# A change to a kernel

A Trainium2 kernel in Tile. Each change is traced through the code before it is run; then its result is given, and at the end why.

## The inputs

From the reference program:

~~~python
D_MODEL = 1024
BATCH = 1
SEQ = 512
DEPTH = 1
DEC_BATCH = 8
DEC_SEQ = 1
PAST_LEN = 2048
PAGE_SIZE = 128
N_HEADS = 16
HEAD_DIM = D_MODEL // N_HEADS
N_KV_HEADS = 4
GROUP = N_HEADS // N_KV_HEADS
KV_W = N_KV_HEADS * HEAD_DIM
D_CONV = D_MODEL
CONV_WIDTH = 31
D_FF = 4 * D_MODEL
CMP_STRIDE = 16
CMP_LEN = 2 * CMP_STRIDE
SLC_BLOCK = 64
SLC_RATIO = SLC_BLOCK // CMP_STRIDE
N_SEL = 16
WINDOW = 512
NSA_Q_BLOCK = 16
EPS = 1e-6
IN_SIZES = (2 * D_CONV, N_HEADS * HEAD_DIM) + (KV_W,) * 6 + (3 * N_HEADS, D_MODEL, D_MODEL)
IN_OFFSETS = tuple(int(v) for v in np.cumsum(IN_SIZES)[:-1])
D_IN = sum(IN_SIZES)
F32 = jnp.float32
kernel_name = "hybrid_conformer_nsa_decode_step"
~~~

The reference program's inputs, by name, type and shape:

~~~text
x_prompt: float32 [1, 512, 1024]
x_sample: float32 [8, 1, 1024]
cache_cmp_kv: float32 [1, 160, 128, 2, 4, 64]
cache_slc_kv: float32 [1, 160, 128, 2, 4, 64]
state_win_kv: float32 [1, 8, 512, 2, 4, 64]
state_conv: float32 [1, 8, 30, 1024]
page_table: int32 [8, 16]
ln1_g: float32 [1, 1024]
w_in: float32 [1, 1024, 6704]
cmp_pos: float32 [1, 32, 2, 64]
cmp_w: float32 [1, 32, 2]
cmp_w1: float32 [1, 2, 64, 64]
cmp_w2: float32 [1, 2, 64, 64]
conv_w: float32 [1, 31, 1024]
conv_b: float32 [1, 1024]
conv_ln_g: float32 [1, 1024]
conv_ln_b: float32 [1, 1024]
w_conv_pw: float32 [1, 1024, 1024]
w_out: float32 [1, 1024, 1024]
ln2_g: float32 [1, 1024]
w_up: float32 [1, 1024, 4096]
w_down: float32 [1, 4096, 1024]
lnf_g: float32 [1024]
~~~

## The kernel

This version passes the check below. Parts that the changes do not touch are left out, as marked.

~~~python
from contextlib import ExitStack, nullcontext
import numpy as np
import concourse.bass as bass
import concourse.tile as tile
from concourse import mybir
from concourse.bass import ds
from concourse._compat import with_exitstack
F32 = mybir.dt.float32
F32R = mybir.dt.float32r
I32 = mybir.dt.int32
AF = mybir.ActivationFunctionType
OP = mybir.AluOpType
AX = mybir.AxisListType
PSUM = bass.MemoryType.PSUM
P = 128
NP_ = 512
NB = 8
T = NP_ + NB
HT = T // 2
D = 1024
KD = D // P
NH = 16
NKV = 4
HD = 64
CW = 31
FF = 4096
EPS = 1e-6
FILL = 3000
KTS_B, SG_B, UY_B = 2, 4, 10
SC_D = (0, 1, 2, 3)
PS1 = {"psd": 2, "pss": 2, "pst": 3, "pso": 1}
PS2 = {"psd": 3, "psx": 3, "psy": 2}
PS3 = {"psd": 4, "pst": 4}
PP_B, DH_B, TQ_B, PT_B, BM_B = 2, 1, 1, 2, 1
SORDER = (8, 9, 0, 1, 2, 3, 4, 5, 6, 7)
RT_E = lambda nc: nc.gpsimd
PRI_C, PRI_S = 2000, 500
W_P, W_D, W_S, W_D2, W_C = 72, 60, 90, 24, 64
BIG = 1e30
FLOOR = 1e25
QS = -(HD ** -0.5)
C_U = 0
C_Q = 2048
C_KC, C_VC, C_KS, C_VS, C_KW, C_VW = (3072 + 256 * i for i in range(6))
C_NG = 4608
C_GC = 4656
C_GA = 5680
def shape_constants():
    f = np.float32
    c = {}
    c["ident"] = np.eye(P, dtype=f)
    p = np.arange(P)
    dist = p[:, None] + 384 - np.arange(512)[None, :]
    c["dbase"] = np.where(dist >= 0, dist, BIG).astype(f)
    t = (np.arange(4)[:, None] * P + p[None, :]).T
    dist = t[:, :, None] - (16 * np.arange(32) + 31)[None, None, :]
    c["dcmp"] = np.where(dist >= 0, dist, BIG).astype(f)
    slopes = np.power(f(2.0), (-8.0 * np.arange(1, NH + 1, dtype=f) / NH).astype(f)).astype(f)
    c["slope"] = np.broadcast_to(slopes, (P, NH)).copy()
    past = 2048
    m = np.arange(P)
    sm = slopes[m % NH][:, None, None]
    p_ = np.arange(P)[None, None, :]
# ... lines 64 to 74 left out
    c["scb"] = np.tile(scb, (4, 1)).astype(f)
# ... lines 76 to 85 left out
    c["iof"] = np.concatenate([(p % 8 * 4)[:, None] + np.arange(4)[None, :], p[:, None] // 8 == np.arange(16)[None, :]],
                              axis=1).astype(f)
    return c
@with_exitstack
def hybrid_layer(ctx: ExitStack, tc: tile.TileContext, I, C, O):
# ... lines 91 to 101 left out
    kv_tok = lambda a: a[0, 0].rearrange("(t p) j h d -> p t j h d", p=P)
    act, dve, pool, pe = nc.scalar, nc.vector, nc.gpsimd, nc.tensor
    def f32(ap):
        return ap.bitcast(F32)
    def area(name, bufs=1, side="left"):
        st = ExitStack()
        return st, st.enter_context(tc.tile_pool(name=name, bufs=bufs, side=side, reuse_waits="tile"))
    consts = ctx.enter_context(tc.tile_pool(name="consts", bufs=1))
    keep_s, keep = area("keep")
    wt_s, wts = area("wts", bufs=2)
# ... lines 112 to 114 left out
    PS = {}
    def phase(name, bufs):
        if PS:
            PS["st"].close()
        PS["st"] = ctx.enter_context(ExitStack())
        PS["p"] = PS["st"].enter_context(tc.tile_pool(name=name, bufs=1, space=PSUM, reuse_waits="tile"))
        PS["n"] = bufs
    def pstile(shape, name, tag):
        return PS["p"].tile(shape, F32, name=name, tag=tag, bufs=PS["n"][tag])
    def psd(name="psd"):
        return pstile([P, HT], name, "psd")
    def pss(shape, name="pss"):
        return pstile(shape, name, "pss")
    def pst(shape, name="pst"):
        return pstile(shape, name, "pst")
    def pso(shape, name="pso"):
        return pstile(shape, name, "pso")
    def psx(shape, name="psx"):
        return pstile(shape, name, "psx")
    def psy(shape, name="psy"):
        return pstile(shape, name, "psy")
    phase("ps1", PS1)
    def const(shape, name, dt=F32):
        return consts.tile(shape, dt, name=name)
    def hold(shape, name, dt=F32):
        return keep.tile(shape, dt, name=name)
    ini, init = area("init")
    def once(shape, name, dt=F32):
        return init.tile(shape, dt, name=name)
    def bcast(ap, n):
        return bass.AP(tensor=ap.tensor, offset=ap.offset, ap=[[0, P], [1, n]])
    def newton(r, v, tmp):
        dve.tensor_mul(tmp, r, r)
        dve.tensor_mul(tmp, tmp, v)
        dve.tensor_scalar(tmp, tmp, -0.5, 1.5, op0=OP.mult, op1=OP.add)
        dve.tensor_mul(r, r, tmp)
    xts = []
# ... lines 152 to 163 left out
    ones = const([P, P], "ones")
    pool.memset(ones, 1.0 / D)
    pti = once([P, NB, 16], "pti", I32)
    nc.scalar.dma_start(pti.rearrange("p b a -> p (b a)"), bcast(I["page_table"], 16 * NB))
# ... lines 168 to 172 left out
    vr = once([40, P], "vr")
    wc = const([P, 32, 2], "wc")
    wp = once([32, 2], "wp")
    pos2 = once([32, 2, 2, HD], "pos2")
    w1bd = const([P, 2, P], "w1bd")
    w2r = once([P, 2, P], "w2r")
    pool.memset(w1bd, 0.0)
    pool.memset(w2r, 0.0)
    w2bd = const([P, 2, P], "w2bd")
    cwr = once([CW, D], "cwr")
    slope = plp.tile([P, NH], F32, name="slope")
    dbase = plp.tile([P, 512], F32, name="dbase")
    dcmp = plp.tile([P, 4, 32], F32, name="dcmp")
# ... lines 186 to 190 left out
    def small_loads():
        nc.sync.dma_start(wc, bcast(I["cmp_w"], 64).rearrange("p (w j) -> p w j", j=2))
        nc.sync.dma_start(wp, I["cmp_w"][0])
        for r in range(2):
# ... lines 195 to 220 left out
    def gather(cache, b, q, g):
        pool.indirect_dma_start(out=g.rearrange("p r f -> p (r f)"), out_offset=None, in_=cache,
                                in_offset=bass.IndirectOffsetOnAxis(ap=gix[:, b, q:q + 1], axis=0))
# ... lines 224 to 227 left out
    def norm1():
        def stats(js):
# ... lines 230 to 241 left out
            newton(rs[:, 0, c], rs[:, 1, c], rs[:, 2, c])
        def scale(j):
            n = P if j < 4 else NB
            dve.scalar_tensor_tensor(xts[j][:n], xts[j][:n], rs[:n, 0, j:j + 1], g1b[:n], op0=OP.mult, op1=OP.mult)
        def turn(j):
            n = P if j < 4 else NB
            for kk in range(2):
                ps = pst([P, 4, P])
                for k in range(4):
                    c = (4 * kk + k) * P
                    pe.transpose(ps[:, k, :n], xts[j][:n, c:c + P], ident[:n, :n])
                oh = hH[:, 4 * kk:4 * kk + 4, P * j:P * j + n]
                act.copy(oh, ps[:, :, :n])
                last = dve.tensor_sub(hL[:, 4 * kk:4 * kk + 4, P * j:P * j + n], ps[:, :, :n], f32(oh))
            return last
        stats((0, 1, 2))
        scale(0)
        scale(1)
        turn(0)
        scale(2)
        turn(1)
        stats((3, 4))
        turn(2)
        scale(3)
        scale(4)
        turn(3)
        last = turn(4)
        dve.tensor_tensor(pta, pti, iof[:, None, 4:].to_broadcast([P, NB, 16]), op=OP.mult)
        dve.tensor_reduce(ptf, pta, axis=AX.X, op=OP.add)
        for b in range(NB):
            dve.scalar_tensor_tensor(gix[:, b], ptf[:, b:b + 1].to_broadcast([P, 4]), 32.0, iof[:, :4], op0=OP.mult, op1=OP.add)
        return last
    hH = hp.tile([P, KD, T], F32R, name="hH", tag="H")
    hL = hp.tile([P, KD, T], F32R, name="hL", tag="L")
    early = {}
    def wfetch(w, pieces, r0=0):
        raw = wts.tile([P, KD, P], F32, name="wraw")
        o = 0
        for c, n in pieces:
            nc.sync.dma_start(raw[:, :, o:o + n], w[r0:r0 + D, c:c + n].rearrange("(k p) c -> p k c", p=P))
            o += n
        return raw
    def wload(w, pieces, r0=0, low=pool):
        raw = early.pop(pieces[0][0], None) or wfetch(w, pieces, r0)
        o = sum(n for c, n in pieces)
        wh = wts.tile([P, KD, P], F32R, name="wh")
        wl = wts.tile([P, KD, P], F32R, name="wl")
        act.copy(wh[:, :, :o], raw[:, :, :o])
        low.tensor_tensor(wl[:, :, :o], raw[:, :, :o], f32(wh[:, :, :o]), op=OP.subtract)
        return wh, wl
    def dense(wh, wl, aH, aL, evac, n=P):
        for hf in range(2):
            ps = psd()
            c = HT * hf
            for k in range(KD):
                pe.matmul(ps[:n], wh[:, k, :n], aH[:, k, c:c + HT], start=(k == 0), stop=False)
                pe.matmul(ps[:n], wh[:, k, :n], aL[:, k, c:c + HT], start=False, stop=False)
                pe.matmul(ps[:n], wl[:, k, :n], aH[:, k, c:c + HT], start=False, stop=(k == KD - 1))
            evac(hf, c, ps)
    def pcols(hf):
        return (0, HT) if hf == 0 else (HT, NP_ - HT)
    Qz = hold([P, 2, NB, 32], "Qz")
    pool.memset(Qz, 0.0)
    KX = hold([P, 2, 16], "KX")
    news = hold([NB, 2, 512], "news")
    gtok = hold([P, 4, 48], "gtok")
    gs16 = hold([32, 3, NB], "gs16")
    gbh = hold([P, 2], "gbh")
    pool.memset(gbh, 0.0)
    ckD = plp.tile([P, NKV, 2, 32], F32R, name="ckD")
    VcD = plp.tile([32, NKV, P], F32R, name="VcD")
    compK = plp.tile([P, 2, NB, P], F32, name="compK")
# ... lines 314 to 318 left out
    def temp(name):
        return temps.tile([P, T], F32, name=name, tag="temp")
    def cmp_kv(ap):
        kvc = qk("kvc")
        kvs = ap.tile([P, 4, NB], F32, name="kvs")
        for f in range(4):
            wh, wl = wload(w_in, [((C_KC, C_VC)[f // 2] + P * (f % 2), P)])
            def ev(hf, c, ps):
                p0, n = pcols(hf)
                act.copy(kvc[:, f, p0:p0 + n], ps[:, :n])
                if hf == 1:
                    dve.tensor_copy(kvs[:, f], ps[:, n:])
            dense(wh, wl, hH, hL, ev)
            yield
        for t in range(5):
            n = P if t < 4 else NB
            ps = pst([P, 4, P])
            for f in range(4):
                pe.transpose(ps[:n, f, :], kvc[:, f, P * t:P * t + P] if t < 4 else kvs[:, f], ident)
            tok = temp("tok")[:, :NP_]
            act.copy(tok[:n], ps[:n].rearrange("p f c -> p (f c)"))
            if t < 4:
                nc.sync.dma_start(o_cmp_p[0, 0, P * t:P * t + P].rearrange("t j h d -> t (j h d)"), tok)
            else:
                nc.sync.dma_start(o_cmp_s[0, :, 0].rearrange("b j h d -> b (j h d)"), tok[:NB])
        yield
        pf = ap.tile([P, 2, 2, 2, 32], F32, name="pf")
        for j in range(2):
            for s in range(2):
                for h in range(2):
                    v = kvc[:, 2 * j + h, :NP_].rearrange("p (c w) -> p c w", w=16)
                    tmp = temp("ptmp")[:, :NP_].rearrange("p (c w) -> p c w", w=16)
                    dve.tensor_tensor(tmp, v, wc[:, 16 * s:16 * s + 16, j][:, None, :].to_broadcast([P, 32, 16]),
                                      op=OP.mult)
                    dve.tensor_reduce(pf[:, s, j, h], tmp, axis=AX.X, op=OP.add)
        for j in range(2):
            dve.tensor_scalar(pf[:, 0, j], pf[:, 0, j], pev[:, j:j + 1], None, op0=OP.add)
        a = pf[:, 0].rearrange("p j h c -> p (j h) c")
        b_ = pf[:, 1].rearrange("p j h c -> p (j h) c")
# ... lines 358 to 360 left out
        hid = ap.tile([P, 2, 64], F32, name="hidp")
        for j in range(2):
            pe.matmul(ps[:, j], w1bd[:, j], pf[:, 0, j].rearrange("p h c -> p (h c)"), start=True, stop=True)
        act.activation(hid, ps, AF.Tanh, scale=0.5)
        dve.scalar_tensor_tensor(hid, hid, 1.0, ps, op0=OP.add, op1=OP.mult)
        ps = pst([P, 2, 32])
        pe.matmul(ps.rearrange("p h c -> p (h c)"), w2bd[:, 0], hid[:, 0], start=True, stop=True)
        for s in range(2):
            for d in range(2):
                act.copy(ckD[64 * d:64 * d + 64, s:4:2, 0], ps[64 * s:64 * s + 64])
                dve.tensor_sub(ckD[64 * d:64 * d + 64, s:4:2, 1], ps[64 * s:64 * s + 64],
                               f32(ckD[64 * d:64 * d + 64, s:4:2, 0]))
        ps = pst([32, 2, P])
        for h in range(2):
            pe.matmul(ps[:, h], hid[:, 1, 32 * h:32 * h + 32], w2bd[:, 1], start=True, stop=True)
        pv = ps.rearrange("p h (s f) -> p (h s) f", s=2)
        act.copy(VcD[:, :, :HD], pv)
        dve.tensor_sub(VcD[:, :, HD:], pv, f32(VcD[:, :, :HD]))
        yield
    def ngates():
        wh, wl = wload(w_in, [(C_NG, 48)])
        ngT = temp("ngT")
        def ev(hf, c, ps):
            act.activation(ngT[:48, c:c + HT], ps[:48], AF.Tanh, scale=0.5)
        dense(wh, wl, hH, hL, ev, n=48)
        dve.tensor_scalar(ngT[:48], ngT[:48], 0.5, 0.5, op0=OP.mult, op1=OP.add)
        ps = pst([P, 4, 48])
        for t in range(4):
            pe.transpose(ps[:, t], ngT[:48, P * t:P * t + P], ident[:48, :48])
        act.copy(gtok, ps)
        for r in range(3):
            for d in range(2):
                nc.sync.dma_start(gs16[16 * d:16 * d + 16, r], ngT[16 * r:16 * r + 16, NP_:])
        for b in range(NB):
            nc.sync.dma_start(gbh[32 * (b % 4):32 * (b % 4) + 16, b // 4:b // 4 + 1], ngT[0:16, NP_ + b:NP_ + b + 1])
        yield
    QC, KV = {}, {}
    def project(g):
        t4 = qk("qkv")
        qc, kv = t4[:, :2], t4[:, 2:]
        kt, vtok = kv[:, 0], kv[:, 1, :NP_].rearrange("p (t r d) -> p t r d", t=4, r=2)
        half, s_ = divmod(g, 2)
        for t in range(2):
            wh, wl = wload(w_in, [(C_Q + 256 * g + P * t, P)])
            def ev(hf, c, ps):
                act.activation(qc[:, t, c:c + HT], ps, AF.Copy, scale=QS)
                if hf == 1:
                    for s in range(2):
                        act.copy(Qz[64 * s_:64 * s_ + 64, half, :, 4 * g + 2 * t + s], qc[64 * s:64 * s + 64, t, NP_:])
            dense(wh, wl, hH, hL, ev)
            yield
        for j in range(2):
            wh, wl = wload(w_in, [((C_KS, C_VS)[j] + 64 * g, 64), ((C_KW, C_VW)[j] + 64 * g, 64)])
            if j == 1:
                kt = temp("kt")
            dense(wh, wl, hH, hL, lambda hf, c, ps: act.copy(kt[:, c:c + HT], ps))
            if j == 0:
                dve.tensor_copy(KX[64 * s_:64 * s_ + 64, half, 0:8], kt[0:64, NP_:])
            yield
            ps = pst([P, 4, P])
            for t in range(4):
                pe.transpose(ps[:, t], kt[:, P * t:P * t + P], ident)
            tok = vtok if j == 1 else temp("tok")[:, :NP_].rearrange("p (t r d) -> p t r d", t=4, r=2)
            act.copy(tok.rearrange("p t r d -> p t (r d)"), ps)
            for r, o in enumerate((o_slc_p, o_win_p)):
                nc.sync.dma_start(kv_tok(o)[:, :, j, g], tok[:, :, r])
            ps = pst([NB, P])
            pe.transpose(ps, kt[:, NP_:], ident)
            for r in range(2):
                dve.tensor_copy(news[:, r, 256 * j + 64 * g:256 * j + 64 * g + 64], ps[:, 64 * r:64 * r + 64])
            if j == 1:
                QC[g], KV[g] = qc, kv
            yield
    def attend(g, ap):
        while g not in QC:
            yield
        rt = ap.tile([P, 8, NP_], F32R, name="rt")
        vt = ap.tile([P, 4, 2, P], F32R, name="vt")
        qc, kv = QC[g], KV[g]
        vtok = kv[:, 1, :NP_].rearrange("p (t r d) -> p t r d", t=4, r=2)
        for r in range(2):
            a = 64 * r
            act.copy(rt[a:a + 64, 4 + 2 * r], kv[a:a + 64, 0, :NP_])
            dve.tensor_sub(rt[a:a + 64, 5 + 2 * r], kv[a:a + 64, 0, :NP_], f32(rt[a:a + 64, 4 + 2 * r]))
        nc.sync.dma_start(f32(rt[64:128, 4:6]), f32(rt[0:64, 4:6]))
        nc.sync.dma_start(f32(rt[0:64, 6:8]), f32(rt[64:128, 6:8]))
        for hh in range(4):
            a, o = 64 * (hh % 2), 64 - 64 * (hh % 2)
            act.copy(rt[a:a + 64, hh], qc[a:a + 64, hh // 2, :NP_])
            RT_E(nc).tensor_tensor(rt[o:o + 64, hh], qc[a:a + 64, hh // 2, :NP_], f32(rt[a:a + 64, hh]), op=OP.subtract)
        act.copy(vt[:, :, :, :HD], vtok)
        RT_E(nc).tensor_tensor(vt[:, :, :, HD:], vtok, f32(vt[:, :, :, :HD]), op=OP.subtract)
        yield
        for hh in range(4):
            h = 4 * g + hh
            dh = ap.tile([P, 512], F32, name="dh", bufs=DH_B)
            dc = ap.tile([P, 4, 32], F32, name="dc", bufs=2)
            pool.tensor_scalar(dh, dbase, slope[:, h:h + 1], 1.0, op0=OP.mult, op1=OP.mult)
            pool.tensor_scalar(dc, dcmp, slope[:, h:h + 1], 1.0, op0=OP.mult, op1=OP.mult)
            po = pso([P, 512])
            for r in range(-1, 2):
                st = ap.tile([P, 3, 4], F32, name="st", bufs=4)
                mn, sm, rr = st[:, 0], st[:, 1], st[:, 2]
                if r < 0:
                    pc = ap.tile([P, 4, 32], F32, name="pc", bufs=2)
                    psc = pss([P, 4, 32])
                    ph = [pc[:, i] for i in range(4)]
                else:
                    pp = ap.tile([P, 1280], F32, name="pp", bufs=PP_B)
                    ph = [pp[:, 64 * i * (i + 1):64 * (i + 1) * (i + 2)] for i in range(4)]
                for i in range(4):
                    nk = P * (i + 1)
                    q = rt[:, hh, P * i:P * i + P]
                    if r >= 0 and i != 1:
                        pb = pss([P, 512])
                    ps = psc[:, i] if r < 0 else pb[:, P:P + nk] if i == 1 else pb[:, :nk]
                    for l in range(2):
                        k = ckD[:, g, l] if r < 0 else rt[:, 4 + 2 * r + l, :nk]
                        pe.matmul(ps, q, k, start=(l == 0), stop=(l == 1))
                    bias = dc[:, i] if r < 0 else dh[:, 384 - P * i:512]
                    dve.tensor_tensor_reduce(out=ph[i], in0=ps, in1=bias, scale=1.0, scalar=FLOOR, op0=OP.add, op1=OP.min,
                                             accum_out=mn[:, i:i + 1])
                    act.activation(ph[i], ph[i], AF.Exp, scale=-1.0, bias=mn[:, i:i + 1], accum_out=sm[:, i:i + 1])
                    if r >= 0:
                        yield
# ... lines 486 to 488 left out
                for i in range(4):
                    if i in SC_D:
                        dve.tensor_scalar(ph[i], ph[i], rr[:, i:i + 1], None, op0=OP.mult)
                    else:
                        pool.tensor_scalar(ph[i], ph[i], rr[:, i:i + 1], 1.0, op0=OP.mult, op1=OP.mult)
                for js in ((0,), (1,), (2, 3)) if r >= 0 else ((0,),):
                    n = P if r >= 0 else 32
                    ps = pst([P, 512])
                    off, o = {}, 0
                    for j in js:
                        off[j] = o
                        for i in range(j, 4):
                            pe.transpose(ps[:n, o:o + P], ph[i][:, P * j:P * j + n], ident)
                            o += P
                    pt = ap.tile([P, 2, 512], F32R, name="pt", bufs=PT_B)
                    act.copy(pt[:n, 0, :o], ps[:n, :o])
                    dve.tensor_sub(pt[:n, 1, :o], ps[:n, :o], f32(pt[:n, 0, :o]))
                    for j in js:
                        v = vt[:, j, r] if r >= 0 else VcD[:, g]
                        for l in range(2):
                            pe.matmul(po[:, P * j:], v, pt[:n, l, off[j]:off[j] + P * (4 - j)], start=(r < 0 and l == 0),
                                      stop=(r == 1 and j == 3 and l == 1), skip_group_check=True)
                    yield
            oc = ap.tile([P, NP_], F32, name="oc", bufs=2)
            a = 64 * (hh % 2)
            act.copy(oc[a:a + 64], po[64 - a:128 - a])
            dve.tensor_add(attnT[a:a + 64, 2 * g + hh // 2, :NP_], po[a:a + 64], oc[a:a + 64])
            yield
    def pool_cache(pp):
        for b in range(NB):
            pl = pp.tile([P, 4, P], F32, name="pl")
            for _ in range(1):
                acc = pp.tile([P, 2, 2, 256], F32, name="acc")
                for q in range(4):
                    g = pp.tile([P, 4, 512], F32, name="cg", bufs=2)
                    gather(cache_c, b, q, g)
                    for r in range(4):
                        for s in range(2):
                            for j in range(2):
                                w = 16 * s + 4 * q + r
                                x = g[:, r, 256 * j:256 * j + 256]
                                if q == 0 and r == 0:
                                    dve.tensor_scalar(acc[:, s, j], x, wc[:, w, j:j + 1], None, op0=OP.mult)
                                else:
                                    dve.scalar_tensor_tensor(acc[:, s, j], x, wc[:, w, j:j + 1], acc[:, s, j],
                                                             op0=OP.mult, op1=OP.add)
                    yield
                ps = pst([P, 4, P])
                for f in range(4):
                    pe.transpose(ps[:, f], acc[:, 0].rearrange("p j f -> p (j f)")[:, P * f:P * f + P], ident)
                for j in range(2):
                    act.activation(pl[:, 2 * j:2 * j + 2], ps[:, 2 * j:2 * j + 2], AF.Identity, bias=pev[:, j:j + 1])
                ps = pst([P, 4, P])
                for f in range(4):
                    pe.transpose(ps[:, f], acc[:, 1].rearrange("p j f -> p (j f)")[:, P * f:P * f + P], ident)
                dve.tensor_add(pl[:, :, :127], pl[:, :, :127], ps[:, :, 1:])
                yield
            for j in range(2):
                for h in range(2):
                    ps = pst([P, P])
                    pe.matmul(ps, w1bd[:, j], pl[:, 2 * j + h], start=True, stop=True)
                    hid = pp.tile([P, P], F32, name="hidc", bufs=2)
                    act.activation(hid, ps, AF.Tanh, scale=0.5)
                    dve.scalar_tensor_tensor(hid, hid, 1.0, ps, op0=OP.add, op1=OP.mult)
                    ps = pst([P, P])
                    if j == 0:
                        pe.matmul(ps, w2bd[:, 0], hid, start=True, stop=True)
                        act.copy(compK[:, h, b], ps)
                    else:
                        pe.matmul(ps, hid, w2bd[:, 1], start=True, stop=True)
                        act.copy(compV[:, b, P * h:P * h + P], ps)
                    yield
    def sample_cmp(bp):
        bt = lambda shape, name: bp.tile(shape, F32, name=name)
# ... lines 563 to 578 left out
        for u in range(2):
            dve.tensor_tensor_reduce(out=pc[:, u], in0=ps[:, u], in1=scb, scale=1.0, scalar=FLOOR, op0=OP.add, op1=OP.min,
                                     accum_out=sv[:, u, 0:1])
            act.activation(pc[:, u], pc[:, u], AF.Exp, scale=-1.0, bias=sv[:, u, 0:1], accum_out=sv[:, u, 1:2])
        dve.tensor_scalar(sv[:, :, 1:2], sv[:, :, 1:2], 1e-30, None, op0=OP.max)
        dve.reciprocal(sv[:, :, 2:3], sv[:, :, 1:2])
# ... lines 585 to 597 left out
        dve.tensor_add(sc[:, 0], sc[:, 0], at(6))
        dve.scalar_tensor_tensor(sc[:, 1], sc[:, 0], 2.0, at(3), op0=OP.mult, op1=OP.add)
        dve.tensor_add(sc[:, 1], sc[:, 1], at(7))
        a = sc[:, 1][:, None, :].to_broadcast([32, 30, 30])
# ... lines 602 to 605 left out
        dve.tensor_add(gt, gt, eq)
        dve.tensor_reduce(sc[:, 0], gt, axis=AX.X, op=OP.add)
        m32 = bt([32, 32], "m32")
        dve.memset(m32, 0.0)
        dve.tensor_scalar(m32[:, 1:31], sc[:, 0], 13.0, BIG, op0=OP.is_ge, op1=OP.mult)
        ps = psx([P, NB, 32])
        for b in range(NB):
            pe.matmul(ps[:, b], eb[:, b], m32, start=True, stop=True)
        dve.tensor_copy(msk, ps)
        nc.sync.dma_start(o_slc_s[0, :, 0].rearrange("b j h d -> b (j h d)"), news[:, 0])
        yield
    class Sample:
        def __init__(self, sp):
            self.sp = sp
            t = lambda sh, n: sp.tile(sh, F32, name=n)
            self.acc = t([P, NB + 2, 256], "sacc")
            self.st = t([P, 2, NB + 2], "sst")
            self.sn = t([32, 2, NB], "snew")
# ... lines 624 to 630 left out
        def first(self):
            ps = psx([P, 2, NB])
            for h in range(2):
                pe.transpose(ps[:, h], self.w0[:, P * h:P * h + P], ident[:NB, :NB])
            dve.tensor_copy(KX[:, :, 8:16], ps)
            ps = psx([32, NB, 2])
            for b in range(NB):
                for h in range(2):
                    pe.matmul(ps[:, b], Qz[:, h, b], KX[:, h, b:b + 9:8], start=(h == 0), stop=(h == 1))
            dve.tensor_copy(self.sn[:, 0], ps[:, :, 0])
            dve.tensor_scalar(self.sn[:, 1], ps[:, :, 1], self.sb_row, None, op0=OP.add)
            yield
        def cached(self, b, q):
            g = self.sp.tile([P, 4, 512], F32, name="sg", bufs=SG_B)
            gather(cache_s, b, q, g)
            return g
        def window(self, b):
            g = self.sp.tile([P, 4, 512], F32, name="sg", bufs=SG_B)
            sw = state_win.rearrange("b l f -> (b l) f")
            nc.sync.dma_start(g[:112], sw[512 * b + 1:512 * b + 449].rearrange("(p r) f -> p r f", r=4))
            nc.sync.dma_start(g[112:127], sw[512 * b + 449:512 * b + 509].rearrange("(p r) f -> p r f", r=4))
            nc.sync.dma_start(g[127:128, 0:3], sw[512 * b + 509:512 * b + 512].rearrange("(p r) f -> p r f", p=1))
            nc.sync.dma_start(g[127:128, 3], news[b:b + 1, 1])
            nc.sync.dma_start(o_win_s[0, b].rearrange("(p r) j h d -> p r (j h d)", r=4), g)
            return g
        def attend(self, col):
            sp, st = self.sp, self.st
            if col < NB:
                bias = sp.tile([P, 4, P], F32, name="bm", tag="bm", bufs=BM_B)
                pool.tensor_tensor(bias.rearrange("p r (n k) -> p r n k", n=32),
                                   self.sb_slc.rearrange("p r (n k) -> p r n k", n=32),
                                   msk[:, col][:, None, :, None].to_broadcast([P, 4, 32, 4]), op=OP.add)
            else:
                bias = self.sb_win
            gs = []
            pq = psy([P, 512])
            for i in range(4):
                b = col if col < NB else 4 * (col - NB) + i
                g = self.cached(b, i) if col < NB else self.window(b)
                gs.append(g)
                kt = []
                for h in range(2):
                    kt.append(sp.tile([P, 512], F32, name="kts", bufs=KTS_B))
                    ps = psx([P, 4, P])
                    for r in range(4):
                        pe.transpose(ps[:, r], g[:, r, P * h:P * h + P], ident)
                    act.copy(kt[h], ps.rearrange("p r k -> p (r k)"))
                for h in range(2):
                    pe.matmul(pq[32 * i:32 * i + 32], Qz[:, h, b], kt[h], start=(h == 0), stop=(h == 1))
                yield
            t = sp.tile([P, 512], F32, name="tq", bufs=TQ_B)
            dve.tensor_tensor_reduce(out=t, in0=pq, in1=bias.rearrange("p r k -> p (r k)"), scale=1.0, scalar=FLOOR,
                                     op0=OP.add, op1=OP.min, accum_out=st[:, 0, col:col + 1])
            act.activation(t, t, AF.Exp, scale=-1.0, bias=st[:, 0, col:col + 1], accum_out=st[:, 1, col:col + 1])
            ps = psx([P, 4, P])
            for r in range(4):
                pe.transpose(ps[:, r], t[:, P * r:P * r + P], ident)
            pt = sp.tile([P, 4, P], F32, name="spt", bufs=TQ_B)
            act.copy(pt, ps)
            yield
            po = psy([P, 256])
            for i in range(4):
                for r in range(4):
                    pe.matmul(po[32 * i:32 * i + 32], pt[:, r, 32 * i:32 * i + 32], gs[i][:, r, 256:], start=(r == 0),
                              stop=(r == 3))
                yield
            act.copy(self.acc[:, col], po)
            yield
        def finish(self):
            st, sn = self.st, self.sn
            t = lambda sh, n: self.sp.tile(sh, F32, name=n)
# ... lines 702 to 732 left out
            rN = self.sp.tile([NB, 2, NB, NH], F32, name="rN", tag="bm", bufs=BM_B)
# ... lines 734 to 765 left out
    U, Y = {}, {}
    cdone = []
    def uytile(name):
        return uy.tile([P, 552], F32, name=name, tag="uy", bufs=UY_B)
    def u_proj():
        for k in range(KD):
            ah = temp("ah")
            wh, wl = wload(w_in, [(C_U + P * k, P)])
            dense(wh, wl, hH, hL, lambda hf, c, ps: act.activation(ah[:, c:c + HT], ps, AF.Copy, scale=0.5))
            yield
            wh, wl = wload(w_in, [(C_U + D + P * k, P)])
            tb = temp("tb")
            u = uytile("u")
            pool.memset(u[:, :30], 0.0)
            def ev(hf, c, ps):
                act.activation(tb[:, c:c + HT], ps, AF.Tanh, scale=0.5)
                dve.scalar_tensor_tensor(u[:, 30 + c:30 + c + HT], tb[:, c:c + HT], 1.0, ah[:, c:c + HT], op0=OP.add,
                                         op1=OP.mult)
            dense(wh, wl, hH, hL, ev)
            act.copy(uT30[:, k], u[:, 512:550])
            U[k] = u
            yield
    def conv_taps(ks, share, tp=None):
        for k in ks:
            while k not in U:
                yield
            u = U[k]
            y = Y[k] = uytile("y")
            yk = y[:, :NP_]
            if share:
                act.activation(yk, u[:, 0:NP_], AF.Identity, scale=cwT[:, k, 0:1], bias=cbv[:, k:k + 1])
            else:
                dve.tensor_scalar(yk, u[:, 0:NP_], cwT[:, k, 0:1], cbv[:, k:k + 1], op0=OP.mult, op1=OP.add)
            for w in range(1, CW):
                if share:
                    tm = tp.tile([P, NP_], F32, name="ctm", bufs=2)
                    act.activation(tm, u[:, w:w + NP_], AF.Copy, scale=cwT[:, k, w:w + 1])
                    pool.tensor_tensor(yk, yk, tm, op=OP.add)
                else:
                    dve.scalar_tensor_tensor(yk, u[:, w:w + NP_], cwT[:, k, w:w + 1], yk, op0=OP.mult, op1=OP.add)
                if w % 4 == 0:
                    yield
            cdone.append(k)
    def conv_sample(bp):
        stT = bp.tile([P, KD, NB, 30], F32, name="stT")
        for a in range(2):
            sr = bp.tile([120, D], F32, name="sr")
            nc.sync.dma_start(sr, state_conv[4 * a:4 * a + 4].rearrange("b w c -> (b w) c"))
            for kk in range(2):
                ps = psx([P, 4, 120])
                for k in range(4):
                    c = P * (4 * kk + k)
                    pe.transpose(ps[:, k], sr[:, c:c + P], ident[:120, :120])
                last = act.copy(stT[:, 4 * kk:4 * kk + 4, 4 * a:4 * a + 4], ps.rearrange("p k (b w) -> p k b w", b=4))
        with tc.issue_after(last.ins):
            nc.scalar.dma_start(o_conv_s[0, :, 0:29], state_conv[:, 1:30])
        yield
        for k in range(KD):
            pool.tensor_tensor(stT[:, k], stT[:, k], cwT[:, k, None, 0:30].to_broadcast([P, NB, 30]), op=OP.mult)
        ys = bp.tile([P, 2, KD, NB], F32, name="ys")
        for k in range(KD):
            dve.tensor_reduce(ys[:, 0, k], stT[:, k], axis=AX.X, op=OP.add)
        dve.tensor_tensor(ys[:, 1], uT30[:, :, 30:38], cwT[:, :, 30:31].to_broadcast([P, KD, NB]), op=OP.mult)
        dve.tensor_add(ys[:, 0], ys[:, 0], ys[:, 1])
        for k in range(KD):
            dve.tensor_scalar(Y[k][:, NP_:T], ys[:, 0, k], cbv[:, k:k + 1], None, op0=OP.add)
        ct = bp.tile([38, D], F32, name="ct")
        for kk in range(2):
            ps = psx([38, 4, P])
            for k in range(4):
                pe.transpose(ps[:, k], uT30[:, 4 * kk + k], ident)
            act.copy(ct[:, 512 * kk:512 * kk + 512], ps.rearrange("p k c -> p (k c)"))
        nc.sync.dma_start(o_conv_p[0, 0], ct[:30])
        nc.sync.dma_start(o_conv_s[0, :, 29], ct[30:38])
        yield
    def colmean(src, eps, out, psum_tile):
        acc = temp("cacc")
        prev = src(0)
        for k in range(1, KD):
            dve.tensor_add(acc, prev, src(k))
            prev = acc
        for hf in range(2):
            ps = psum_tile([P, HT])
            pe.matmul(ps, ones, acc[:, HT * hf:HT * hf + HT], start=True, stop=True)
            dve.tensor_scalar(out[:, HT * hf:HT * hf + HT], ps, eps, None, op0=OP.add)
    def square(src, name):
        t = temp(name)
        act.activation(t, src, AF.Square)
        return t
    def conv_norm(cH, cL):
        mean = temp("mean")
# ... lines 857 to 868 left out
        for k in range(KD):
            dve.tensor_mul(Y[k][:, :T], Y[k][:, :T], rv)
            th = temp("th")
            v = temp("vv")
            act.activation(v, Y[k][:, :T], AF.Identity, scale=half_ln[:, k:k + 1], bias=half_ln[:, 8 + k:9 + k])
            act.activation(th, v, AF.Tanh)
            dve.scalar_tensor_tensor(v, th, 1.0, v, op0=OP.add, op1=OP.mult)
            act.copy(cH[:, k], v)
            dve.tensor_sub(cL[:, k], v, f32(cH[:, k]))
            yield
    def gate_attn():
        for k in range(KD):
            wh, wl = wload(w_in, [(C_GA + P * k, P)])
            ga = temp("ga")
            def ev(hf, c, ps):
                act.activation(ga[:, c:c + HT], ps, AF.Tanh, scale=0.5)
                p0, n = pcols(hf)
                a = attnT[:, k, p0:p0 + n]
                dve.scalar_tensor_tensor(a, ga[:, p0:p0 + n], 1.0, a, op0=OP.add, op1=OP.mult)
            dense(wh, wl, hH, hL, ev)
            dve.tensor_scalar(sA[:, k], ga[:, NP_:], 1.0, None, op0=OP.add)
            yield
    def gate_conv():
        for k in range(KD):
            wh, wl = wload(w_in, [(C_GC + P * k, P)])
            gc = GC[k] = gcp.tile([P, T], F32, name="gc", bufs=KD)
            dense(wh, wl, hH, hL, lambda hf, c, ps: act.activation(gc[:, c:c + HT], ps, AF.Tanh, scale=0.5))
            yield
    def merge(cH, cL, mH, mL):
        for k in range(KD):
            gc = GC[k]
            wh, wl = wload(w_pw, [(P * k, P)])
            def ev(hf, c, ps):
                g = gc[:, c:c + HT]
                dve.scalar_tensor_tensor(g, g, 1.0, ps, op0=OP.add, op1=OP.mult)
                dve.tensor_add(g, attnT[:, k, c:c + HT], g)
                act.activation(mH[:, k, c:c + HT], g, AF.Copy, scale=0.5)
                dve.scalar_tensor_tensor(mL[:, k, c:c + HT], g, 0.5, f32(mH[:, k, c:c + HT]), op0=OP.mult, op1=OP.subtract)
            dense(wh, wl, cH, cL, ev)
            yield
    def run(*gens):
        gens = [[g, n, 0.0] for g, n in gens]
        while gens:
            e = min(gens, key=lambda e: (e[2] + 0.5) / e[1])
            try:
                next(e[0])
                e[2] += 1
            except StopIteration:
                gens.remove(e)
    def seq(*gens):
        for g in gens:
            yield from g
    def urgent(g, n):
        while True:
            h = tc.high_priority(offset=n) if n else nullcontext()
            with h:
                try:
                    next(g)
                except StopIteration:
                    return
            yield
    class low_priority:
        def __enter__(self):
            self.g = tc.high_priority(offset=-FILL)
            self.g.__enter__()
        def __exit__(self, *a):
            self.g.__exit__(*a)
    def filler(g):
        while True:
            with low_priority():
                try:
                    next(g)
                except StopIteration:
                    return
            yield
    for c in (C_KC, C_KC + P):
        early[c] = wfetch(w_in, [(c, P)])
    with tc.manual_schedule():
        last = norm1()
    small_loads()
    small_prep()
    ini.close()
    def after_start(g):
        while True:
            with tc.issue_after(last.ins):
                try:
                    next(g)
                except StopIteration:
                    return
            yield
    qk_s, qkp = area("qkp")
    def qk(name):
        return qkp.tile([P, 4, T], F32, name=name, tag="qk", bufs=2)
    pa, ap = area("ap")
    pl2_s, plp2 = area("plp2", side="right")
    def project_all():
        yield from cmp_kv(plp2)
        yield from ngates()
        for g in range(NKV):
            yield from project(g)
    run((seq(*[attend(g, ap) for g in range(NKV)]), 4 * (1 + 4 * 15)), (project_all(), W_D),
        (after_start(pool_cache(plp2)), W_P))
    pl2_s.close()
    pa.close()
    qk_s.close()
    phase("ps2", PS2)
    uy_s, uy = area("uy")
    gc_s, gcp = area("gcp")
    sA = gcp.tile([P, KD, NB], F32, name="sA")
    GC = {}
    cc = []
    def sample_stage():
        cs, cp_ = area("cmpp", side="right")
        yield from urgent(sample_cmp(cp_), PRI_C)
        cs.close()
        plp_s.close()
        ss_, sp = area("sp", side="right")
        S = Sample(sp)
        yield from urgent(S.first(), PRI_C)
        for col in SORDER:
            yield from urgent(S.attend(col), PRI_S)
        yield from urgent(S.finish(), PRI_S)
        ss_.close()
    run((sample_stage(), W_S), (seq(u_proj(), gate_attn()), W_D2), (conv_taps(tuple(range(KD)), False), W_C))
    cs, cp_ = area("cvs", side="right")
    run((conv_sample(cp_), 1))
    cs.close()
    xs_, x1p = area("x1", side="right")
    x1 = x1p.tile([P, KD, T], F32, name="x1")
    c2s, c2 = area("c2", side="right")
    cH = c2.tile([P, KD, T], F32R, name="cH")
    cL = c2.tile([P, KD, T], F32R, name="cL")
    dve.tensor_mul(attnT[:, :, NP_:], attnT[:, :, NP_:], sA)
    run((conv_norm(cH, cL), 12))
    run((gate_conv(), 8))
    phase("ps3", PS3)
    gs, gp = area("gp", side="right")
    for j in range(5):
        n = P if j < 4 else NB
        xt = gp.tile([P, D], F32, name="xr", tag="p4", bufs=2)
        nc.sync.dma_start(xt[:n], xp[P * j:P * j + P] if j < 4 else xs)
        for kk in range(2):
            ps = pst([P, 4, P])
            for k in range(4):
                c = (4 * kk + k) * P
                pe.transpose(ps[:, k, :n], xt[:n, c:c + P], ident[:n, :n])
            act.copy(x1[:, 4 * kk:4 * kk + 4, P * j:P * j + n], ps[:, :, :n])
    gs.close()
    mH = hp.tile([P, KD, T], F32R, name="mH", tag="H")
    mL = hp.tile([P, KD, T], F32R, name="mL", tag="L")
    run((merge(cH, cL, mH, mL), 1))
    c2s.close()
    gc_s.close()
    uy_s.close()
    xg_s, xgp = area("xg", side="right")
    xgH = xgp.tile([P, KD, T], F32R, name="xgH")
    xgL = xgp.tile([P, KD, T], F32R, name="xgL")
    for k in range(KD):
        wh, wl = wload(w_out, [(P * k, P)])
        def ev(hf, c, ps):
            dve.tensor_add(x1[:, k, c:c + HT], x1[:, k, c:c + HT], ps)
        dense(wh, wl, mH, mL, ev)
        act.activation(xgH[:, k], x1[:, k], AF.Copy, scale=g2v[:, k:k + 1])
        dve.scalar_tensor_tensor(xgL[:, k], x1[:, k], g2v[:, k:k + 1], f32(xgH[:, k]), op0=OP.mult, op1=OP.subtract)
    r2 = temp("r2")
    colmean(lambda k: square(x1[:, k], "xsq"), EPS, r2, pst)
    dve.reciprocal(r2, r2)
    fa = hp.tile([P, KD, T], F32, name="fa", tag="H")
    as_, apool = area("at")
    aT = {}
    def up(hc):
        a = aT[hc] = apool.tile([P, 2, 4, T], F32R, name="aT", bufs=3)
        for k in range(4):
            wh, wl = wload(w_up, [(512 * hc + P * k, P)], low=dve)
            def ev(hf, c, ps):
                rl = temp("rl")
                act.activation(rl[:, :HT], ps, AF.Relu)
                act.activation(a[:, 0, k, c:c + HT], rl[:, :HT], AF.Square)
                dve.tensor_mul(rl[:, :HT], rl[:, :HT], rl[:, :HT])
                dve.tensor_sub(a[:, 1, k, c:c + HT], rl[:, :HT], f32(a[:, 0, k, c:c + HT]))
            dense(wh, wl, xgH, xgL, ev)
    def down(q):
        a0, a1 = aT[2 * q], aT[2 * q + 1]
        class cat:
            def __init__(self, l):
                self.l = l
            def __getitem__(self, ix):
                p, k, c = ix
                return (a0, a1)[k // 4][p, self.l, k % 4, c]
        for k in range(KD):
            wh, wl = wload(w_down, [(P * k, P)], r0=D * q, low=dve)
            def ev(hf, c, ps):
                a = fa[:, k, c:c + HT]
                if q == 0:
                    act.copy(a, ps)
                else:
                    dve.tensor_add(a, a, ps)
                if q == 3:
                    dve.tensor_mul(a, a, r2[:, c:c + HT])
                    dve.tensor_add(a, a, x1[:, k, c:c + HT])
# ... lines 1069 to 1079 left out
    gfb = ep.tile([P, D], F32, name="gfb")
    nc.sync.dma_start(gfb, bass.AP(tensor=I["lnf_g"].tensor, offset=I["lnf_g"].offset, ap=[[0, P], [1, D]]))
    for j in range(5):
        n = P if j < 4 else NB
        yt = ep.tile([P, D], F32, name="yt", bufs=3)
        sv = ep.tile([P, 4], F32, name="fsv", bufs=2)
# ... lines 1086 to 1090 left out
        sq = ep.tile([P, D], F32, name="sqf")
        act.activation(sq[:n], yt[:n], AF.Square, accum_out=sv[:n, 0:1])
        dve.tensor_scalar(sv[:n, 1:2], sv[:n, 0:1], 1.0 / D, EPS, op0=OP.mult, op1=OP.add)
        act.activation(sv[:n, 2:3], sv[:n, 1:2], AF.Sqrt)
        dve.reciprocal(sv[:n, 3:4], sv[:n, 2:3])
        newton(sv[:n, 3:4], sv[:n, 1:2], sv[:n, 2:3])
        dve.scalar_tensor_tensor(yt[:n], yt[:n], sv[:n, 3:4], gfb[:n], op0=OP.mult, op1=OP.mult)
        nc.sync.dma_start(o_yp[0, P * j:P * j + P] if j < 4 else o_ys.rearrange("b s d -> (b s) d"), yt[:n])
    for st in (es, hp_s, tm_s, wt_s, keep_s, xg_s, xs_, PS["st"]):
        st.close()
_INS = ["x_prompt", "x_sample", "cache_cmp_kv", "cache_slc_kv", "state_win_kv", "state_conv", "page_table", "ln1_g", "w_in",
        "cmp_pos", "cmp_w", "cmp_w1", "cmp_w2", "conv_w", "conv_b", "conv_ln_g", "conv_ln_b", "w_conv_pw", "w_out",
        "ln2_g", "w_up", "w_down", "lnf_g"]
_OUTS = [(1, 512, 1024), (8, 1, 1024), (1, 1, 512, 2, 4, 64), (1, 8, 1, 2, 4, 64), (1, 1, 512, 2, 4, 64),
         (1, 8, 1, 2, 4, 64), (1, 1, 512, 2, 4, 64), (1, 8, 512, 2, 4, 64), (1, 1, 30, 1024), (1, 8, 30, 1024)]
def kernel(**inputs):
    import concourse.bacc as bacc
    from concourse.bass_utils import run_bass_kernel_spmd
    nc = bacc.Bacc("TRN2", target_bir_lowering=False, num_devices=1)
    arrays, I, C, O = {}, {}, {}, []
    for name in _INS:
        a = np.ascontiguousarray(inputs[name])
        arrays[f"in_{name}_dram"] = a
        I[name] = nc.dram_tensor(f"in_{name}_dram", a.shape, mybir.dt.from_np(a.dtype), kind="ExternalInput").ap()
    for name, a in shape_constants().items():
        arrays[f"c_{name}_dram"] = a
        C[name] = nc.dram_tensor(f"c_{name}_dram", a.shape, F32, kind="ExternalInput").ap()
    for i, shape in enumerate(_OUTS):
        O.append(nc.dram_tensor(f"out_{i}_dram", shape, F32, kind="ExternalOutput").ap())
    with tile.TileContext(nc) as tc:
        hybrid_layer(tc, I, C, O)
    r = run_bass_kernel_spmd(nc, [arrays], core_ids=[0])
    return tuple(r.results[0][f"out_{i}_dram"] for i in range(len(_OUTS)))
~~~

## The check

Each version is built for the chip and then run in the instruction-level simulator with its race detector on. The run must end, and the outputs must be finite and agree with the reference within bounds. A version can fail by a data race, a semaphore race, a deadlock, NaN or inf, wrong values, a read of memory that it has not written, or a refusal by the build. The simulator fills memory that was never written with NaN and refuses most reads of bytes that still belong to an earlier tile. Tile gives a tile its slot at its first write; tiles of one tag take their slots in the order in which the code first writes them, while other ready work may be reordered; a deadlock over slots is found when the kernel is built.

## Change 1, to the kernel above

~~~diff
--- before.py
+++ after.py
@@ -33,6 +33,9 @@
 PS3 = {"psd": 4, "pst": 4}
 PP_B, DH_B, TQ_B, PT_B, BM_B = 2, 1, 1, 2, 1
 SORDER = (8, 9, 0, 1, 2, 3, 4, 5, 6, 7)
+POOL_B, PTM_B, QK_B = (0, 2, 4, 6), 2, 1
+CONV_D = (0, 2, 3, 5, 6)
+CONV_S = (1, 4, 7)
 RT_E = lambda nc: nc.gpsimd
 PRI_C, PRI_S = 2000, 500
 W_P, W_D, W_S, W_D2, W_C = 72, 60, 90, 24, 64
@@ -524,14 +527,21 @@
                     gather(cache_c, b, q, g)
                     for r in range(4):
                         for s in range(2):
+                            w = 16 * s + 4 * q + r
+                            share = s == 1 and b in POOL_B
+                            if share:
+                                tm = acc[:, 1] if q == 0 and r == 0 else pp.tile([P, 2, 256], F32, name="ptm", bufs=PTM_B)
                             for j in range(2):
-                                w = 16 * s + 4 * q + r
                                 x = g[:, r, 256 * j:256 * j + 256]
-                                if q == 0 and r == 0:
+                                if share:
+                                    act.activation(tm[:, j], x, AF.Copy, scale=wc[:, w, j:j + 1])
+                                elif q == 0 and r == 0:
                                     dve.tensor_scalar(acc[:, s, j], x, wc[:, w, j:j + 1], None, op0=OP.mult)
                                 else:
                                     dve.scalar_tensor_tensor(acc[:, s, j], x, wc[:, w, j:j + 1], acc[:, s, j],
                                                              op0=OP.mult, op1=OP.add)
+                            if share and (q or r):
+                                pool.tensor_tensor(acc[:, 1], acc[:, 1], tm, op=OP.add)
                     yield
                 ps = pst([P, 4, P])
                 for f in range(4):
@@ -927,6 +937,17 @@
                 except StopIteration:
                     return
             yield
+    def alternate(a, n, b, m):
+        live = [(a, n), (b, m)]
+        while live:
+            for e in list(live):
+                for _ in range(e[1]):
+                    try:
+                        next(e[0])
+                    except StopIteration:
+                        live.remove(e)
+                        break
+                    yield
     class low_priority:
         def __enter__(self):
             self.g = tc.high_priority(offset=-FILL)
@@ -958,7 +979,7 @@
             yield
     qk_s, qkp = area("qkp")
     def qk(name):
-        return qkp.tile([P, 4, T], F32, name=name, tag="qk", bufs=2)
+        return qkp.tile([P, 4, T], F32, name=name, tag="qk", bufs=QK_B)
     pa, ap = area("ap")
     pl2_s, plp2 = area("plp2", side="right")
     def project_all():
@@ -989,7 +1010,8 @@
             yield from urgent(S.attend(col), PRI_S)
         yield from urgent(S.finish(), PRI_S)
         ss_.close()
-    run((sample_stage(), W_S), (seq(u_proj(), gate_attn()), W_D2), (conv_taps(tuple(range(KD)), False), W_C))
+    run((sample_stage(), W_S), (alternate(u_proj(), 2, gate_attn(), 1), W_D2), (conv_taps(CONV_D, False), 8 * len(CONV_D)),
+        (conv_taps(CONV_S, True, gcp), 8 * len(CONV_S)))
     cs, cp_ = area("cvs", side="right")
     run((conv_sample(cp_), 1))
     cs.close()
~~~

### Trace

1. The hunks, in order.
   - Constants: `POOL_B, PTM_B, QK_B = (0, 2, 4, 6), 2, 1`, `CONV_D`, `CONV_S`.
   - `pool_cache`: for even `b`, the `s == 1` half goes through `act.activation` into `tm` (tag `ptm`, 2 slots of 2 KiB, pool `plp2`), then `pool.tensor_tensor` adds into `acc[:, 1]`.
   - `alternate`: a new generator.
   - `qk`: tag `qk` goes from 2 slots to `bufs=QK_B`, that is 1.
   - Phase-2 `run`: `u_proj` and `gate_attn` are interleaved 2:1. The taps split into a VectorE generator and a shared one that puts `ctm` (2 slots of 2 KiB) in `gcp`.

2. `pool_cache`, first trip `b=0, q=0, r=0, s=1`. `share` is true and `tm = acc[:, 1]`, shape [P, 2, 256]. The two activations write `tm[:, 0]` and `tm[:, 1]`, so all of `acc[:, 1]` is written before any add. At `r=1` `tm` is a fresh `ptm`; both `j` write it, then `if share and (q or r)` adds it. The last trip, `q=3, r=3, s=1`, gives `w = 16+12+3 = 31`, inside `wc`'s 32. For `s=0`, `w` runs 0 to 15 and keeps the VectorE path. For odd `b`, `share` is false and both halves take the old path. The sum has the same terms in the same order.

3. Operand legality there: `acc`, `tm` and `g` are SBUF tiles, and GpSimd touches no PSUM. The scale is a `[P, 1]` operand, which the Trainium skill's ScalarE page allows. `x` starts at multiples of 256 elements of fp32. The pool add follows two ScalarE writes through tile accesses, so Tile adds the waits. This place closes. Two `ptm` slots release at the add, which needs only `acc` and `tm`, so they add no cycle of their own.

4. The `qk` tag. Users in code order: `kvc`, then `qkv` for g = 0, 1, 2, 3. With one slot, the first write of `qkv(g+1)` waits for every access of `qkv(g)`. The last readers are in `attend(g)`: `act.copy(rt[a:a + 64, 4 + 2 * r], kv[...])`, the `qc` copies and the two `vt` writes, all before its first yield in the working part. Can `attend(g)`'s opening always run before `project(g+1)` needs the slot, without needing something of `project(g+1)` itself?

5. What `attend(1)`'s opening needs: `rt = ap.tile([P, 8, NP_], F32R, name="rt")` in `ap`, opened by `area("ap")` with `bufs=1`. The first write of `rt(1)` therefore waits until `rt(0)` is released, which is after the last score matmul of `attend(0)`'s fourth head. That head also needs `pst` tiles for its `pe.transpose(ps[:n, o:o + P], ph[i]...)`. So a chain exists: `qkv(2)` waits for `attend(1)`'s opening, which waits for `attend(0)`'s heads to finish with `rt(0)`. The question becomes whether `project(2)` has `pst` tiles ahead of some of `attend(0)`'s.

6. Yield counts. `cmp_kv` prints 4 + 1 + 1 = 6 (three lines between its `b_` and `hid` are left out; no yield is assumed there). `ngates` has 1. Each `project` has 2 for `t` and 2 per `j`, so 6. `attend` has 1 for the opening, then per head 1 for r = -1, 7 each for r = 0 and 1, and 1 at the end, so 16; total 65 per g. The weight `4 * (1 + 4 * 15)` = 244 assumes 61, which is only a weight: the final head yield is not counted in it.

7. `run` picks the smallest `(count + 0.5) / weight`, with weights 244, 60 and 72. `QC[0]` is set in the project generator's 13th step (count 12), key 12.5/60 = 0.208. Until then `attend` spends its steps in `while g not in QC: yield`: counts 0 to 50, the last at 50.5/244 = 0.207. Its opening is at count 51, key 0.211. The 64 head steps are counts 52 to 115, key 0.215 to 0.473. `attend(1)`'s opening is at count 116, key 116.5/244 = 0.477.

8. `project(1)` covers counts 13 to 18, key 0.225 to 0.308. Its slot needs only `attend(0)`'s opening, traced at 0.211, which uses no `pst`. That one proceeds. `kvc` to `qkv(0)` also proceeds: the printed readers of `kvc` belong to `cmp_kv`, traced earlier, and need nothing of `project(0)`.

9. `project(2)` covers counts 19 to 24, key 19.5/60 = 0.325 to 0.408. Its first write, `act.activation(qc[:, t, c:c + HT], ps, AF.Copy, scale=QS)`, is at 0.325. At count 22, key 0.375, it takes `ps = pst([P, 4, P])` and runs `pe.transpose(ps[:, t], kt[:, P * t:P * t + P], ident)`, where `kt = kv[:, 0]` is part of `qkv(2)`. `attend(0)` at key 0.375 is near count 91, so about 24 of its steps, with many `pst` tiles, come later in the code.

10. The wait cycle under one slot:
   - `pst` tiles are first written in code order, so `attend(0)`'s later `pst` tiles follow `project(2)`'s transposes.
   - Those transposes read `kt`, whose evacuation writes `qkv(2)`.
   - `qkv(2)` has no slot until `attend(1)`'s opening has read `qkv(1)`.
   - That opening writes `rt(1)`, which has no slot until `attend(0)` finishes with `rt(0)`.
   - `attend(0)`'s remaining heads read `rt(0)`, and cannot finish: each softmax round's transposes take `pst`, and `pp` (2 slots), `pt` and the single `pso` are released only through those later steps.

   Three `pst` slots do not help, since order and not count is what blocks. Reordering of ready work does not help either, since each edge is a slot or data dependence.

11. Does the same count also condemn two slots? Then `qkv(2)` needs only `attend(0)`'s opening (0.211). `qkv(3)` needs `attend(1)`'s opening, and `project(3)`'s first `pst` comes at count 28, key 28.5/60 = 0.475, after `attend(0)`'s last step at 115.5/244 = 0.473. The earlier tiles therefore drain. The two-slot version is free of this cycle, which agrees with its passing and supports the count.

12. Could the hidden lines shift the result? Extra yields in `cmp_kv` would start `attend(0)` later by about four attend steps per project step, while delaying `project(2)` by the same key. The gap between 0.375 and 0.477 is kept. The left-out lines inside `attend` sit between the score loop and the scaling; a yield there would only lengthen `attend(0)`.

13. Phase 2, briefly. `ctm` is written by `act.activation` before the pool add reads it, in the SBUF pool `gcp`, still open then. `CONV_D` and `CONV_S` together cover 0 to 7, so every `Y[k]` exists for `conv_sample`. `gate_attn` scales only the first 512 columns of `attnT`, and the sample columns are scaled later by `sA`. `alternate` ends properly: it removes an exhausted generator and breaks. The `uy` tag still has ten slots for 16 tiles, with each `u` freed by its own taps; no cycle shows in a short look.

14. Space: 4 KiB is added in `plp2` against one freed `qk` slot of 4·520·4 = 8320 bytes. In phase 2, `ctm` adds 4 KiB to `gcp`; the full total cannot be formed from the printed lines, so a refusal there stays merely possible.

15. Ranking: the slot cycle of steps 9 and 10 follows from code order and holds on every schedule, and the build's slot allocation should find it. The expected result is a deadlock over the `qk`, `rt` and `pst` slots.

Verdict before the run: it deadlocks (chance of passing: 4 in 100).

### Result

The version deadlocked.

~~~text
DeadlockException: Deadlock detected!
Tile rt_2921 (needed by I-2929, InstTensorCopy from kernel.py::452) is waiting for a slot of tag 'rt' (without tag= or offset=, a tile's tag is its name) of pool 'ap' (bufs=1); all of that tag's slots are held by rt_1237.
Tile qkv_1953 (needed by I-1985, InstActivation from kernel.py::409) is waiting for a slot of tag 'qk' of pool 'qkp' (bufs=1); all of that tag's slots are held by qkv_1315.
Tile vt_2922 (needed by I-2937, InstTensorCopy from kernel.py::454) is waiting for a slot of tag 'vt' (without tag= or offset=, a tile's tag is its name) of pool 'ap' (bufs=1); all of that tag's slots are held by vt_1238.
Tile psd_2070 (needed by I-2071, InstMatmult from kernel.py::300) is waiting for a slot of tag 'psd' (without tag= or offset=, a tile's tag is its name) of pool 'ps1' (bufs=2); all of that tag's slots are held by psd_1960, psd_1986.
Tile wh_2373 (needed by I-2375, InstTensorCopy from kernel.py::292) is waiting for a slot of tag 'wh' (without tag= or offset=, a tile's tag is its name) of pool 'wts' (bufs=2); all of that tag's slots are held by wh_2066, wh_2195.
Tile wraw_2703 (needed by I-2704, InstDMACopy from kernel.py::284) is waiting for a slot of tag 'wraw' (without tag= or offset=, a tile's tag is its name) of pool 'wts' (bufs=2); all of that tag's slots are held by wraw_2370, wraw_2593.
Tile dh_2939 (needed by I-2941, InstTensorScalarPtr from kernel.py::461) is waiting for a slot of tag 'dh' (without tag= or offset=, a tile's tag is its name) of pool 'ap' (bufs=1); all of that tag's slots are held by dh_2522.
Tile acc_2992 (needed by I-2999, InstActivation from kernel.py::537) is waiting for a slot of tag 'acc' (without tag= or offset=, a tile's tag is its name) of pool 'plp2' (bufs=1); all of that tag's slots are held by acc_2258.
[cut]
~~~

## Trying a fix

Step 10 found it: rt_2921 waiting on rt_1237 and qkv_1953 waiting on qkv_1315 are its two slot edges, set off by `QK_B` = 1. The message is cut. A repair must trace `project(g)` after `attend(g - 1)`'s opening; restoring two slots would undo the saving.

~~~diff
--- before.py
+++ after.py
@@ -398,6 +398,8 @@
             nc.sync.dma_start(gbh[32 * (b % 4):32 * (b % 4) + 16, b // 4:b // 4 + 1], ngT[0:16, NP_ + b:NP_ + b + 1])
         yield
-    QC, KV = {}, {}
+    QC, KV, opened = {}, {}, set()
     def project(g):
+        while g and g - 1 not in opened:
+            yield
         t4 = qk("qkv")
         qc, kv = t4[:, :2], t4[:, 2:]
@@ -454,4 +456,5 @@
         act.copy(vt[:, :, :, :HD], vtok)
         RT_E(nc).tensor_tensor(vt[:, :, :, HD:], vtok, f32(vt[:, :, :, :HD]), op=OP.subtract)
+        opened.add(g)
         yield
         for hh in range(4):
~~~

Every printed reader of a `qkv` tile now precedes the next tile's first write in code order, so the `qk` wait points backward. The generators cannot wait on each other forever: `attend(g - 1)` opens on `project(g - 1)` alone. In phase 2 at most eight `u` plus two unfinished `y` tiles claim `uy`'s ten slots. The SBUF total with `ctm` and `ptm` cannot be formed from printed lines and remains the main risk. Chance of passing: 80 in 100.

The patched version passed the check.

The run confirms, in the build and the simulator and not on a chip, that the gate removes the deadlock and that space suffices. It cures the fault and keeps every hunk; it gives up tracing `project(2)`, and the first steps of `project(3)`, amid `attend(0)`'s heads. The tracing order was not the only repair, as "must" had it: two `qk` slots, or a second slot each for `rt` and `vt`, were other places, untried. Two forecast readings need correcting: "alone" omits that `seq` must first finish `attend(g - 2)`; finished `y` tiles keep `uy` slots too, each matched by a freed `u`.

## Why change 1 failed

The deciding rule comes from the check's text: tiles of one tag are first written in the order in which the code writes them. A slot wait is therefore safe when every access that frees the slot needs only earlier code. The old two slots protected these lines, because `project(2)` then needed only `attend(0)`'s opening.

The build's deadlock search applies that rule whatever else is reordered, so the patch cures the fault for the check.

On a chip. The build stops while the instructions are being ordered, so no program exists and nothing reaches a chip.

The trace in hindsight. The verdict was right, and by the real cause. Steps 5, 9 and 10 decided it, and they hold on a recount of the printed lines. The message confirms the `qkv` and `rt` waits; its printed part does not name `pst`, so that link rests on the code order. Step 6 assumed that no yield stands in the left-out lines of `cmp_kv`, and step 12 weighed what a yield there or in the left-out lines of `attend` would change. The possible space refusal of step 14 and the brief look at phase 2 in step 13 are settled by the patched version passing with those lines unchanged.

To carry over. When a tag shared by interleaved generators loses a slot, find which consumer step frees it and what that step itself waits for, here `rt`, and check whether the producer's code emits tiles of another ordered tag, here `pst`, before the earlier consumer has finished with its own.
